# A change to a kernel

A Trainium2 kernel in Tile for eight cores. Each change is traced through the code before it is run; then its result is given, and at the end why.

## The inputs

From the reference program:

~~~python
D_MODEL = 1024
BATCH = 1
SEQ = 512
DEPTH = 1
CHUNK = 64
N_MEM = 256
HEAD_DIM = 64
FOX_HEADS = 8
CHUNK_HEADS = 8
FOX_WIDTH = FOX_HEADS * HEAD_DIM
CHUNK_WIDTH = CHUNK_HEADS * HEAD_DIM
IN_COLS = 3 * FOX_WIDTH + FOX_HEADS + 3 * CHUNK_WIDTH
Q_BLOCK = 128
LEFT_CHUNKS = 8
REL_CLIP = 128
NUM_REL = CHUNK + REL_CLIP
MEM_HEADS = 4
MEM_HEAD_DIM = D_MODEL // MEM_HEADS
D_FF = -(-8 * D_MODEL // 768) * 256
EPS = 1e-6
NEG_INF = -1e30
kernel_name = "hybrid_fox_chunkrel_memxattn_block"
_drawn_inputs = setup_float32
def setup_float32(seed: int = 0) -> dict:
    key = jax.random.key(0)
    ks = jax.random.split(key, 24)
    def nrm(k, shape, scale):
        return scale * jax.random.normal(k, shape, jnp.float32)
    def gain(k, n):
        return 1.0 + nrm(k, (DEPTH, n), 0.05)
    s_d = D_MODEL ** -0.5
    w_in = jnp.concatenate([
        nrm(ks[0], (DEPTH, D_MODEL, 3 * FOX_WIDTH), s_d),
        nrm(ks[1], (DEPTH, D_MODEL, FOX_HEADS), 0.1 * s_d),
        nrm(ks[2], (DEPTH, D_MODEL, 3 * CHUNK_WIDTH), s_d),
    ], axis=-1)
    b_fgate = jnp.linspace(3.0, 7.0, FOX_HEADS)[None, :] + nrm(ks[3], (DEPTH, FOX_HEADS), 0.3)
    return {
        "x": jax.random.normal(ks[4], (BATCH, SEQ, D_MODEL), jnp.float32),
        "mem": jax.random.normal(ks[5], (BATCH, N_MEM, D_MODEL), jnp.float32),
        "g_mix_pre": gain(ks[6], D_MODEL),
        "w_in": w_in,
        "b_fgate": b_fgate,
        "rel_bias": nrm(ks[7], (DEPTH, CHUNK_HEADS, NUM_REL), 0.5),
        "g_fox_out": gain(ks[8], FOX_WIDTH),
        "g_chunk_out": gain(ks[9], CHUNK_WIDTH),
        "w_out": nrm(ks[10], (DEPTH, D_MODEL, D_MODEL), s_d),
        "g_mix_post": gain(ks[11], D_MODEL),
        "g_mem_pre": gain(ks[12], D_MODEL),
        "g_mem_kv": gain(ks[13], D_MODEL),
        "w_mem_q": nrm(ks[14], (DEPTH, D_MODEL, D_MODEL), s_d),
        "w_mem_kv": nrm(ks[15], (DEPTH, D_MODEL, 2 * D_MODEL), s_d),
        "w_mem_o": nrm(ks[16], (DEPTH, D_MODEL, D_MODEL), s_d),
        "g_mem_post": gain(ks[17], D_MODEL),
        "g_ffn_pre": gain(ks[18], D_MODEL),
        "w_gate_up": nrm(ks[19], (DEPTH, D_MODEL, 2 * D_FF), s_d),
        "w_down": nrm(ks[20], (DEPTH, D_FF, D_MODEL), D_FF ** -0.5),
        "g_ffn_post": gain(ks[21], D_MODEL),
    }
def setup_float32(seed=0):
    import zlib
    import numpy as np
    out = dict(_drawn_inputs(seed))
    spreads = {}
    factors = {}
    for name, (base, spread) in spreads.items():
        noise = np.random.default_rng([zlib.crc32(name.encode()), seed]).standard_normal(out[name].shape)
        drawn = base * np.exp(spread * noise) if base else spread * noise
        out[name] = __import__('jax').numpy.asarray(drawn.astype(out[name].dtype))
    for name, factor in factors.items():
        out[name] = (out[name] * factor).astype(out[name].dtype)
    return out
def setup_inputs():
    return {k: jnp.asarray(v).astype(jnp.bfloat16) for k, v in setup_float32(0).items()}
~~~

## The kernel

This version passes the check below. Parts that the changes do not touch are left out, as marked.

~~~python
import concourse.bass as bass
from concourse import mybir
from concourse.libnrt import PhysicalAddress, logical_to_physical_core_id
from concourse.replica_groups import get_dma_mask_from_physical
BF = mybir.dt.bfloat16
F32 = mybir.dt.float32
ACT = mybir.ActivationFunctionType
OP = mybir.AluOpType
AX = mybir.AxisListType
NEG = -1e30
EPS = 1e-6
GROUPS = [list(range(8))]
SYNC = mybir.DependencyInfo(mybir.DependencyClass.Sync, mybir.DependencyReason.DATA)
def input_shard_spec():
    return {
        "mem": (None, "hbm", None),
        "w_mem_o": (None, ("core_a", "core_b"), None),
    }
def kernel(tc, ins, outs):
    nc = tc.nc
    out = outs[0]
    V, S, T, P, G = nc.vector, nc.scalar, nc.tensor, nc.sync, nc.gpsimd
    def after(dma, inst):
        tc.add_manual_dep(dma.ins, inst.ins.name, SYNC, reason="hold a bulk load back")
    with (
        tc.manual_schedule(),
        tc.tile_pool(name="w", bufs=1) as wp,
        tc.tile_pool(name="rot", bufs=2) as rp,
        tc.tile_pool(name="att", bufs=4) as tp8,
        tc.tile_pool(name="dram", bufs=1, space=bass.MemoryType.DRAM) as dp,
        tc.tile_pool(name="psS", bufs=4, space=bass.MemoryType.PSUM) as pS,
        tc.tile_pool(name="psM", bufs=3, space=bass.MemoryType.PSUM) as pM,
        tc.tile_pool(name="psW", bufs=1, space=bass.MemoryType.PSUM) as pW,
    ):
        pools = {"S": pS, "M": pM, "W": pW}
        def ps(tag="M", shape=(128, 512), dt=F32):
            return pools[tag].tile(list(shape), dt, tag="ps" + tag, name="ps" + tag)
        ecm = tc.tile_pool(name="early", bufs=1)
        ep = ecm.__enter__()
        ident = wp.tile([128, 128], BF, name="ident")
        V.memset(ident[:], 0.0)
        fk = wp.tile([128, 2], F32, name="fk")
        V.memset(fk[:, 0:1], 1.0)
        V.memset(fk[:, 1:2], 0.0)
        ones = wp.tile([128, 512], BF, name="ones")
        V.memset(ones[:], 1.0)
        vpid = nc.vector.partition_id()
        jrev = wp.tile([128, 128], BF, name="jrev")
        V.memset(jrev[:], 0.0)
        triu = wp.tile([128, 128], BF, name="triu")
        V.memset(triu[:], 1.0)
        mk = wp.tile([128, 128], F32, name="mk")
        V.memset(mk[:], 0.0)
        onesf = wp.tile([128, 1], F32, name="onesf")
        V.memset(onesf[:], 1.0)
        epsb = {}
        for n in (512, 1024):
            epsb[n] = wp.tile([128, 1], F32, name=f"eps{n}")
            V.memset(epsb[n][:], n * EPS)
        pair = wp.tile([128, 128], F32, name="pair")
        V.memset(pair[:], 0.0)
        mfl = wp.tile([128, 256], F32, name="mfl")
        V.memset(mfl[:], 0.0)
        nlx = wp.tile([128, 8, 2, 2], BF, name="nlx")
        V.memset(nlx[:], 0.0)
        hl = wp.tile([128, 4, 64], BF, name="hl")
# ... lines 67 to 70 left out
        grow = wp.tile([64, 128], BF, name="grow")
        S.dma_start(out=grow[0:8, :], in_=ins["g_mix_pre"][0].rearrange("(k p) -> k p", p=128))
        bfb = wp.tile([128, 8], BF, name="bfb")
        S.dma_start(out=bfb[:], in_=ins["b_fgate"][0:1, :].to_broadcast([128, 8]))
        S.preload_act_table_set("natural_log_exp_and_others")
        rb = ins["rel_bias"][0]
        extd = dp.tile([2, 384], BF, name="extd")
# ... lines 78 to 82 left out
        farb = wp.tile([128, 2, 1], BF, name="farb")
# ... lines 84 to 90 left out
        def load_g(n, nm, rows=8):
            G.dma_start(out=grow[n:n + rows, :], in_=ins[nm][0].rearrange("(k p) -> k p", p=128))
# ... lines 93 to 96 left out
        hank = wp.tile([128, 2, 256], BF, name="hank")
# ... lines 98 to 101 left out
        gkrow = wp.tile([8, 128], BF, name="gkrow")
# ... lines 103 to 105 left out
        xt = [ep.tile([128, 1024], BF, name=f"x{i}") for i in range(4)]
        win = ins["w_in"][0].rearrange("(k p) c -> p k c", p=128)
        wf = wp.tile([128, 8, 2], BF, name="wf")
        wv = ep.tile([128, 8, 128], BF, name="wv")
        wqm = ep.tile([128, 8, 128], BF, name="wqm")
        wkm = ep.tile([128, 8, 128], BF, name="wkm")
        mem = ep.tile([128, 1024], BF, name="mem")
# ... lines 113 to 116 left out
        P.dma_start(out=wf[:], in_=win[:, :, bass.ds((pid % 4) * 2 + 1536, 2)])
        P.dma_start(out=xt[3][:], in_=x[384:512, :])
        P.dma_start(out=wqm[:], in_=win[:, :, bass.ds(cb, 128)])
        after(P.dma_start(out=wkm[:], in_=win[:, :, bass.ds(cb + 512, 128)]), gate0)
        after(P.dma_start(out=wv[:], in_=win[:, :, bass.ds(cb + 1024, 128)]), gate1)
        P.dma_start(out=mem[:], in_=ins["mem"][0])
        hd = pid // 2
        wkv = ins["w_mem_kv"][0].rearrange("(k p) c -> p k c", p=128)
        wk = ep.tile([128, 8, 256], BF, name="wk")
        wvm = ep.tile([128, 8, 256], BF, name="wvm")
        wo = ep.tile([128, 2, 1024], BF, name="wo")
        wqf = wp.tile([128, 8, 1024], BF, name="wqf")
        wqr = ins["w_mem_q"][0].rearrange("(k p) c -> p k c", p=128)
        P.dma_start(out=wk[:], in_=wkv[:, :, bass.ds(hd * 256, 256)])
        P.dma_start(out=wvm[:], in_=wkv[:, :, bass.ds(hd * 256 + 1024, 256)])
        P.dma_start(out=wo[:], in_=ins["w_mem_o"][0].rearrange("(k p) c -> p k c", p=128))
        wout = wp.tile([128, 8, 1024], BF, name="wout")
# ... lines 134 to 137 left out
        def warm(dep, n):
            w = ps("W")
            for _ in range(n):
                T.matmul(w[0:dep.shape[-1], :], lhsT=dep, rhs=ones[:], start=True, stop=True)
        def isqrt(o, i, n):
            S.activation(out=o, in_=i, func=ACT.Ln, bias=epsb[n][:])
            return S.activation(out=o, in_=o, func=ACT.Exp, scale=-0.5)
        warm(ones[:, 0:128], 3)
        gT = wp.tile([128, 56], F32, name="gT")
        gmix, gpo, gmp, gmpo, gfpre, goc = [gT[:, 8 * n:8 * n + 8] for n in range(6)]
        gps = ps("M", (128, 1024), BF)
        T.transpose(gps[:, 0:8], grow[0:8, :], ident[0:8, 0:8])
        V.tensor_scalar(out=gmix, in0=gps[:, 0:8], scalar1=32.0, scalar2=None, op0=OP.mult)
        flag = wp.tile([128, 1], F32, name="flag")
        nflag = wp.tile([128, 1], F32, name="nflag")
        negf = wp.tile([128, 1], F32, name="negf")
        bff = wp.tile([128, 2], F32, name="bff")
        V.tensor_copy(flag[:], fk[:, bass.ds(vpid // 4, 1)])
        V.tensor_scalar(out=nflag[:], in0=flag[:], scalar1=-1.0, scalar2=1.0, op0=OP.mult, op1=OP.add)
        V.tensor_scalar(out=negf[:], in0=flag[:], scalar1=-1.0, scalar2=None, op0=OP.mult)
        hT = ep.tile([128, 8, 512], BF, name="hT")
        ss = wp.tile([128, 4], F32, name="ss")
        rx = wp.tile([128, 4], F32, name="rx")
        def xpose(i, ks):
            t = ps("S", (128, 1024), BF)
            for k in ks:
                T.transpose(t[:, k * 128:k * 128 + 128], xt[i][:, k * 128:k * 128 + 128], ident[:])
            return t
        def xout(i, t, ks):
            k0, n = ks[0], len(ks)
            V.tensor_copy(hT[:, k0:k0 + n, i * 128:i * 128 + 128], t[:, k0 * 128:k0 * 128 + n * 128].rearrange("p (a b) -> p a b", a=n))
        fps = ps("M")
        def gate_mm(i):
            for k in range(8):
                T.matmul(fps[:, 2 * i:2 * i + 2], lhsT=hT[:, k, i * 128:i * 128 + 128], rhs=wf[:, k, :], start=(k == 0), stop=(k == 7))
        for i in range(4):
            junk = rp.tile([128, 1024], BF, name="junk")
            S.activation(out=junk[:], in_=xt[i][:], func=ACT.Square, accum_out=ss[:, i:i + 1])
        for i in range(3):
# ... lines 177 to 179 left out
            if i == 1:
                V.tensor_copy(bff[:], bfb[:, bass.ds((vpid % 4) * 2, 2)])
                V.tensor_scalar(out=mfl[:, 0:128], in0=mk[:], scalar1=flag[:], scalar2=None, op0=OP.mult)
        V.tensor_tensor(out=wf[:], in0=wf[:], in1=gmix.unsqueeze(2).to_broadcast([128, 8, 2]), op=OP.mult)
        t0 = xpose(3, range(4))
        t1 = xpose(3, range(4, 8))
        xout(3, t0, range(4))
        xout(3, t1, range(4, 8))
        for i in range(3):
            gate_mm(i)
        isqrt(rx[:], ss[:], 1024)
        gate_mm(3)
        mss = wp.tile([128, 1], F32, name="mss")
        mr = wp.tile([128, 1], F32, name="mr")
        mT = ep.tile([128, 8, 128], BF, name="mT")
        kvT = ep.tile([128, 4, 128], BF, name="kvT")
        bm = wp.tile([128, 1024], BF, name="bm")
        def mem_t():
            t = ps("M", (128, 1024), BF)
            for k in range(8):
                T.transpose(t[:, k * 128:k * 128 + 128], mem[:, k * 128:k * 128 + 128], ident[:])
            S.copy(mT[:].rearrange("p a b -> p (a b)"), t[:])
        qT = wp.tile([128, 512], BF, name="qT")
        kT = wp.tile([128, 512], BF, name="kT")
        def scale_v(w, ks):
            for k in ks:
                V.tensor_scalar(out=w[:, k, :], in0=w[:, k, :], scalar1=gmix[:, k:k + 1], scalar2=None, op0=OP.mult)
        def scale_s(w, ks):
            for k in ks:
                S.activation(out=w[:, k, :], in_=w[:, k, :], func=ACT.Copy, scale=gmix[:, k:k + 1])
        qp, kp = ps("S"), ps("S")
        def q_mm(k):
            T.matmul(qp[:], lhsT=wqm[:, k, :], rhs=hT[:, k, :], start=(k == 0), stop=(k == 7))
        def k_mm(k):
            T.matmul(kp[:], lhsT=wkm[:, k, :], rhs=hT[:, k, :], start=(k == 0), stop=(k == 7))
        rhl = wp.tile([128, 2, 4], BF, name="rhl")
        fl = wp.tile([128, 4, 2], F32, name="fl")
        z = wp.tile([128, 4, 2], F32, name="z")
        az = wp.tile([128, 4, 2], F32, name="az")
        lz = wp.tile([128, 4, 2], F32, name="lz")
        nl = wp.tile([128, 4, 2], F32, name="nl")
        scale_v(wqm, (0, 1, 2))
        V.tensor_tensor(out=fl[:], in0=fps[:, 0:8].rearrange("p (a b) -> p a b", a=4), in1=rx[:].unsqueeze(2).to_broadcast([128, 4, 2]), op=OP.mult)
        V.tensor_tensor(out=z[:], in0=fl[:], in1=bff[:].unsqueeze(1).to_broadcast([128, 4, 2]), op=OP.add)
        V.scalar_tensor_tensor(out=az[:], in0=z[:], scalar=-1.0, in1=z[:], op0=OP.mult, op1=OP.max)
        V.tensor_copy(rhl[:, 0, :], rx[:])
        V.tensor_tensor(out=rhl[:, 1, :], in0=rx[:], in1=rhl[:, 0, :], op=OP.subtract)
        scale_v(wqm, (3,))
        scale_s(wqm, (4, 5))
        S.activation(out=lz[:], in_=az[:], func=ACT.Exp, scale=-1.0)
        S.activation(out=lz[:], in_=lz[:], func=ACT.Ln, bias=onesf[:, 0:1])
# ... lines 231 to 233 left out
        rbp = ps("M")
        for i in range(4):
            for b in range(2):
                T.matmul(rbp[:, i * 128:i * 128 + 128], lhsT=rhl[:, b, i:i + 1].to_broadcast([128, 128]), rhs=ident[:], start=(b == 0), stop=(b == 1))
        rbc = wp.tile([128, 512], F32, name="rbc")
        S.copy(rbc[:], rbp[:])
        for k in (3, 6, 7):
            q_mm(k)
        V.scalar_tensor_tensor(out=nl[:], in0=z[:], scalar=0.0, in1=lz[:], op0=OP.min, op1=OP.subtract)
        V.tensor_scalar(out=nlx[:, 4:8, 0, :], in0=nl[:], scalar1=negf[:], scalar2=None, op0=OP.mult)
        V.scalar_tensor_tensor(out=nlx[:, 4:8, 1, :], in0=nl[:], scalar=negf[:], in1=nlx[:, 4:8, 0, :], op0=OP.mult, op1=OP.subtract)
        cps = ps("M")
        for j in range(4):
            T.matmul(cps[:, 0:16], lhsT=triu[:] if j == 0 else ones[:, 0:128], rhs=nlx[:, 4 - j:8 - j, :, :], start=(j == 0), stop=(j == 3))
        scale_v(wkm, range(4))
        scale_s(wkm, range(4, 8))
        c2 = cps[:, 0:16].rearrange("p (a b h) -> p a b h", a=4, b=2)
        c3 = wp.tile([128, 4, 2], F32, name="c3")
        hlv = hl[:].rearrange("p a (h b) -> p a h b", h=2)
        V.tensor_copy(c3[:], c2[:, :, 0, :])
        V.tensor_tensor(out=c3[:], in0=c2[:, :, 1, :], in1=c3[:], op=OP.add)
        V.tensor_copy(hlv[:, :, :, 0], c3[:])
        V.tensor_tensor(out=hlv[:, :, :, 1], in0=c3[:], in1=hlv[:, :, :, 0], op=OP.subtract)
        nfar = wp.tile([128, 2], F32, name="nfar")
        G.tensor_scalar(out=nfar[:], in0=farb[:].rearrange("p a b -> p (a b)"), scalar1=nflag[:], scalar2=-1.0, op0=OP.mult, op1=OP.mult)
        mfh = wp.tile([128, 2, 256], F32, name="mfh")
# ... lines 260 to 262 left out
        vv = wp.tile([128, 4, 128], BF, name="vv")
        vts = {}
        def vproj(i):
            if i % 2 == 0:
                vts[i // 2] = ps("M" if i == 0 else "W")
            vt = vts[i // 2]
            for k in range(8):
                T.matmul(vt[:, (i % 2) * 128:(i % 2) * 128 + 128], lhsT=hT[:, k, i * 128:i * 128 + 128], rhs=wv[:, k, :], start=(k == 0), stop=(k == 7))
        def vout(e):
            vt = vts[e // 2]
            if e == 0:
                for i in range(2):
                    S.activation(out=vv[:, i, :], in_=vt[:, i * 128:i * 128 + 128], func=ACT.Copy, scale=rx[:, i:i + 1])
            else:
                return V.tensor_tensor(out=vv[:, 2:4, :], in0=vt[:, 0:256].rearrange("p (a b) -> p a b", a=2), in1=rx[:, 2:4].unsqueeze(2).to_broadcast([128, 2, 128]), op=OP.mult)
        scale_v(wv, range(4))
        G.tensor_tensor(out=wv[:, 4:8, :], in0=wv[:, 4:8, :], in1=gmix[:, 4:8].unsqueeze(2).to_broadcast([128, 4, 128]), op=OP.mult)
        for k in (0, 4, 1, 5):
            k_mm(k)
        rps = ps("M")
        for i in range(4):
            T.matmul(rps[0:64, i * 128:i * 128 + 128], lhsT=hl[:, i, :], rhs=ident[:], start=True, stop=True)
        crow = wp.tile([64, 512], BF, name="crow")
        S.copy(crow[:], rps[0:64, :])
        bps = ps("M")
        T.matmul(bps[:], lhsT=jrev[:], rhs=hank[:].rearrange("p a b -> p (a b)"), start=True, stop=True)
        for k in (2, 6, 3, 7):
            k_mm(k)
        vproj(0)
        V.scalar_tensor_tensor(out=qT[:], in0=qp[:], scalar=0.125, in1=rbc[:], op0=OP.mult, op1=OP.mult)
        biasT = wp.tile([128, 2, 256], BF, name="biasT")
        V.scalar_tensor_tensor(out=biasT[:].rearrange("p a b -> p (a b)"), in0=bps[:], scalar=nflag[:], in1=mfh[:].rearrange("p a b -> p (a b)"), op0=OP.mult, op1=OP.add)
        V.tensor_tensor(out=kT[:], in0=kp[:], in1=rbc[:], op=OP.mult)
        mj = rp.tile([128, 1024], BF, name="junk")
        S.activation(out=mj[:], in_=mem[:], func=ACT.Square, accum_out=mss[:])
        isqrt(mr[:], mss[:], 1024)
        mem_t()
        mhl = wp.tile([128, 2], BF, name="mhl")
        V.tensor_copy(mhl[:, 0:1], mr[:])
        V.tensor_tensor(out=mhl[:, 1:2], in0=mr[:], in1=mhl[:, 0:1], op=OP.subtract)
        gps2 = ps("W", (128, 1024), BF)
        T.transpose(gps2[:, 0:8], gkrow[:], ident[0:8, 0:8])
        gkv = wp.tile([128, 8], F32, name="gkv")
        V.tensor_scalar(out=gkv[:], in0=gps2[:, 0:8], scalar1=32.0, scalar2=None, op0=OP.mult)
        xTo = wp.tile([128, 512], BF, name="xTo")
        G.tensor_copy(xTo[:].rearrange("p (a b) -> p a b", a=8), hT[:, :, bass.ds(gpid * 64, 64)])
        gprow = wp.tile([1, 1024], BF, name="gprow")
# ... lines 310 to 313 left out
        def scale_kv(w, k0, n):
            G.tensor_tensor(out=w[:, k0:k0 + n, :], in0=w[:, k0:k0 + n, :], in1=gkv[:, k0:k0 + n].unsqueeze(2).to_broadcast([128, n, 256]), op=OP.mult)
        scale_kv(wk, 0, 8)
        scale_kv(wvm, 0, 8)
        gm16 = wp.tile([128, 8], F32, name="gm16")
        oT = wp.tile([128, 512], BF, name="oT")
        banks, sps, pes, pts, rzs = {}, {}, {}, {}, {}
        def scores(i):
# ... lines 322 to 325 left out
                banks[i] = [ps("M" if i == 1 else "S") for _ in range(2)]
                sp = [b[:, 0:w] for b in banks[i]]
            for h in range(2):
                T.matmul(sp[h], lhsT=ones[32 * h:32 * h + 2, 0:128], rhs=crow[32 * h:32 * h + 2, 0:w], start=True, stop=True, skip_group_check=True)
            for h in range(2):
                hp = slice(64 * h, 64 * h + 64)
                T.matmul(sp[h], lhsT=qT[hp, q0:w], rhs=kT[hp, 0:w], start=False, stop=True, skip_group_check=True)
            for h in range(2):
                if i > 0:
                    T.matmul(sp[h][:, q0 - 128:q0], lhsT=biasT[:, h, 128:256], rhs=ident[:], start=False, stop=True, skip_group_check=True)
                T.matmul(sp[h][:, q0:w], lhsT=biasT[:, h, 0:128], rhs=ident[:], start=False, stop=True, skip_group_check=True)
            sps[i] = sp
        nms = {}
        def nmax(i):
            sp = sps[i]
            nms[i] = tp8.tile([128, 2], F32, name="nm")
            for h in range(2):
                V.tensor_reduce(out=nms[i][:, h:h + 1], in_=sp[h], axis=AX.X, op=OP.max, negate=True)
        def softmax(i):
            sp, w = sps[i], (i + 1) * 128
            if i not in nms:
                nmax(i)
            zs = tp8.tile([128, 2], F32, name="zs")
            pe = [tp8.tile([128, 512], BF, name=f"pe{h}") for h in range(2)]
            for h in range(2):
                S.activation(out=pe[h][:, 0:w], in_=sp[h], func=ACT.Exp, bias=nms[i][:, h:h + 1], accum_out=zs[:, h:h + 1])
            pes[i] = (pe, zs)
        def zrec(i):
            rz = tp8.tile([128, 2], BF, name="rz")
            with nc.allow_low_precision(reason="the factor is rounded like the probabilities it scales"):
                V.reciprocal(out=rz[:], in_=pes[i][1][:])
            rzs[i] = rz
        def flip(i):
            w = (i + 1) * 128
            pt = tp8.tile([128, 2, 512], BF, name="pt")
            t = ps("S", (128, 1024), BF)
            for h in range(2):
                for j in range(i + 1):
                    cs = slice(h * w + j * 128, h * w + j * 128 + 128)
                    T.transpose(t[:, cs], pes[i][0][h][:, j * 128:j * 128 + 128], ident[:])
            pts[i] = (pt, t)
        def flip_out(i):
            w = (i + 1) * 128
            pt, t = pts[i]
            V.tensor_copy(pt[:, :, 0:w], t[:, 0:2 * w].rearrange("p (a b) -> p a b", a=2))
        zts = {}
        def zbc(i0):
            t = ps("M")
            for i in (i0, i0 + 1):
                for h in range(2):
                    T.matmul(t[64 * h:64 * h + 64, (i - i0) * 128:(i - i0) * 128 + 128], lhsT=rzs[i][:, h:h + 1].to_broadcast([128, 64]), rhs=ident[:], start=True, stop=True)
            if i0 == 0:
                for b in range(2):
                    T.matmul(t[:, 256:384], lhsT=mhl[:, b:b + 1].to_broadcast([128, 128]), rhs=ident[:], start=(b == 0), stop=(b == 1))
            zts[i0] = t
        def zout(i0):
            rzb = wp.tile([128, 384], F32, name=f"rzb{i0}")
            n = 256 if i0 else 384
            S.copy(rzb[:, 0:n], zts[i0][:, 0:n])
            zts[i0] = rzb
        def pv(i):
            q0, w = i * 128, (i + 1) * 128
            o = ps("S")
            for j in range(i + 1):
                for h in range(2):
                    T.matmul(o[64 * h:64 * h + 64, 0:128], lhsT=vv[:, j, 64 * h:64 * h + 64], rhs=pts[i][0][:, h, j * 128:j * 128 + 128], start=(j == 0), stop=(j == i))
            c = (i % 2) * 128
            return V.tensor_tensor(out=oT[:, q0:w], in0=o[:, 0:128], in1=zts[i - i % 2][:, c:c + 128], op=OP.mult)
        def mem_kv(s):
            t = ps("M")
            for d in range(2):
                for k in range(8):
                    T.matmul(t[:, d * 128:d * 128 + 128], lhsT=(wk, wvm)[s][:, k, d * 128:d * 128 + 128], rhs=mT[:, k, :], start=(k == 0), stop=(k == 7))
            return t
        def mem_kv_out(s, t):
            o = kvT[:, 2 * s:2 * s + 2, :]
            if s == 0:
                V.tensor_tensor(out=o, in0=t[:, 0:256].rearrange("p (a b) -> p a b", a=2), in1=zts[0][:, 256:384].unsqueeze(1).to_broadcast([128, 2, 128]), op=OP.mult)
            else:
                S.copy(o.rearrange("p a b -> p (a b)"), t[:, 0:256])
        def mem_b(n):
            t = ps("M")
            for d in range(2):
                T.matmul(t[:], lhsT=kvT[:, 2 + d, :], rhs=wo[:, d, n * 512:n * 512 + 512], start=(d == 0), stop=(d == 1))
            return t
        def mem_bout(n, t, eng):
            o = bm[:, n * 512:n * 512 + 512]
            if eng is V:
                return V.tensor_scalar(out=o, in0=t[:], scalar1=mr[:], scalar2=None, op0=OP.mult)
            return S.activation(out=o, in_=t[:], func=ACT.Copy, scale=mr[:])
        orecv = wp.tile([128, 8, 64], BF, name="orecv")
        with tc.collective(replica_groups=GROUPS, shared_outs=[orecv[:]], sems=1) as cc:
# ... lines 418 to 426 left out
            softmax(1)
            softmax(0)
            zrec(3)
            flip(3)
            flip_out(3)
            flip(2)
            flip_out(2)
            zrec(2)
            vproj(2)
            flip(1)
            zrec(1)
            flip_out(1)
            vproj(3)
            flip(0)
            zrec(0)
            flip_out(0)
            vout(0)
            gate3 = vout(2)
            zbc(2)
            zout(2)
            pv(3)
            zbc(0)
            zout(0)
            pv(2)
            pv(1)
            gate2 = pv(0)
            for ks, gate in ((slice(0, 1), gate3), (slice(1, 4), gate2), (slice(4, 8), gate2)):
                after(P.dma_start(out=wqf[:, ks, :], in_=wqr[:, ks, :]), gate)
            inc = cc.remote_dma_broadcast_einops(orecv[:], oT[:].rearrange("p (s f) -> p s f", s=8), remote_sem=sem, rearrange="R p S f -> S p R f")
            gps3 = ps("W", (128, 1024), BF)
            T.transpose(gps3[:, 0:48], grow[0:48, :], ident[0:48, 0:48])
            V.tensor_scalar(out=goc, in0=gps3[:, 40:48], scalar1=float(512 ** 0.5), scalar2=None, op0=OP.mult)
            mem_kv_out(0, mem_kv(0))
            V.tensor_scalar(out=gT[:, 8:40], in0=gps3[:, 8:40], scalar1=32.0, scalar2=None, op0=OP.mult)
            V.tensor_scalar(out=gm16[:], in0=gmp, scalar1=1.0 / 16, scalar2=None, op0=OP.mult)
            gc16 = wp.tile([128, 8], F32, name="gc16")
            V.tensor_tensor(out=gc16[:], in0=gm16[:], in1=gpo, op=OP.mult)
            cc.wait_inc(sem, inc, acquire=[orecv[:]])
        kall = wp.tile([128, 8, 2, 128], BF, name="kall")
        ball = [wp.tile([128, 8, 768 - 512 * n], BF, name=f"ball{n}") for n in range(2)]
        def r8(ap):
            return ap.rearrange("p (a b) -> p a b", a=8)
        def gb(g):
            return g.unsqueeze(2).to_broadcast([128, 8, 64])
        def rstd(src_sq, name, dt=F32):
            t = ps("M")
            for k in range(8):
                T.matmul(t[:, 0:64], lhsT=ones[:, 0:128], rhs=src_sq[:, k * 64:k * 64 + 64], start=(k == 0), stop=(k == 7))
            l = rp.tile([128, 64], F32, name="rstdl")
            S.activation(out=l[:], in_=t[:, 0:64], func=ACT.Ln, bias=epsb[1024][:])
            r = wp.tile([128, 64], dt, name=name)
            S.activation(out=r[:], in_=l[:], func=ACT.Exp, scale=-0.5)
            return r
        def rbb(r):
            return r[:].unsqueeze(1).to_broadcast([128, 8, 64])
        def half(ap, b):
            return ap[:, b * 256:b * 256 + 256].rearrange("p (a b) -> p a b", a=4)
        def h4(ap):
            return ap.rearrange("p (a b) -> p a b", a=4)
        def gb4(g, b):
            return g[:, 4 * b:4 * b + 4].unsqueeze(2).to_broadcast([128, 4, 64])
        def rb4(r):
            return r[:].unsqueeze(1).to_broadcast([128, 4, 64])
        of = orecv[:].rearrange("p a b -> p (a b)")
        with tc.collective(replica_groups=GROUPS, shared_outs=[kall[:], ball[0][:], ball[1][:]], sems=3, stream="w") as cc:
            inck = cc.remote_dma_broadcast_einops(kall[:].rearrange("p r k s -> p r (k s)"), kvT[:, 0:2, :].rearrange("p k s -> p (k s)"), remote_sem=cc.sems[0], repeat="R p f -> S p R f")
            osq = wp.tile([128, 512], BF, name="post_sq")
            og = rp.tile([128, 512], BF, name="tmpa")
            for b in range(2):
                S.activation(out=osq[:, 256 * b:256 * b + 256], in_=of[:, 256 * b:256 * b + 256], func=ACT.Square)
                V.tensor_tensor(out=half(og, b), in0=orecv[:, 4 * b:4 * b + 4, :], in1=gb4(goc, b), op=OP.mult)
            xg16 = wp.tile([128, 512], BF, name="xg16")
            G.tensor_tensor(out=r8(xg16[:]), in0=r8(xTo[:]), in1=gb(gm16[:]), op=OP.mult)
            t = ps("M")
            for k in range(8):
                T.matmul(t[:, (k // 4) * 64:(k // 4) * 64 + 64], lhsT=ones[:, 0:128], rhs=osq[:, k * 64:k * 64 + 64], start=(k % 4 == 0), stop=(k % 4 == 3))
            ro = wp.tile([128, 128], F32, name="ro")
            isqrt(ro[:], t[:, 0:128], 512)
            mx2 = {}
            for b in range(2):
                for g in range(2):
                    mx2[b, g] = ps("S")
                    for c in range(4):
                        for k in range(4 * g, 4 * g + 4):
                            T.matmul(mx2[b, g][:, c * 64:c * 64 + 64], lhsT=wout[:, k, (4 * b + c) * 128:(4 * b + c) * 128 + 128], rhs=og[:, k * 64:k * 64 + 64], start=(k == 4 * g), stop=(k == 4 * g + 3))
            mixp = [rp.tile([128, 512], BF, name="tmpb") for _ in range(2)]
            mix = wp.tile([128, 512], BF, name="mix")
            sq = wp.tile([128, 512], BF, name="post_sq")
            ygm = wp.tile([128, 512], BF, name="post_ygm")
            for b in range(2):
                for g in range(2):
                    V.tensor_tensor(out=half(mixp[g], b), in0=h4(mx2[b, g][:, 0:256]), in1=ro[:, g * 64:g * 64 + 64].unsqueeze(1).to_broadcast([128, 4, 64]), op=OP.mult)
                bs = slice(256 * b, 256 * b + 256)
                V.tensor_tensor(out=mix[:, bs], in0=mixp[0][:, bs], in1=mixp[1][:, bs], op=OP.add)
                S.activation(out=sq[:, bs], in_=mix[:, bs], func=ACT.Square)
            for b in range(2):
                V.tensor_tensor(out=half(ygm, b), in0=half(mix, b), in1=gb4(gc16, b), op=OP.mult)
            mem_kv_out(1, mem_kv(1))
            r1 = rstd(sq, "p1r", BF)
            mem_bout(0, mem_b(0), S)
            bcopy = mem_bout(1, mem_b(1), S)
            incb = [cc.remote_dma_broadcast_einops(ball[n][:], bm[:, cs], remote_sem=cc.sems[1 + n], repeat="R p f -> S p R f") for n, cs in ((0, slice(0, 768)), (1, slice(768, 1024)))]
            gpp = ps("M")
            for q in range(4):
                T.matmul(gpp[32 * q:32 * q + 32, 0:256], lhsT=ones[0:1, 0:32], rhs=gprow[:, 256 * q:256 * q + 256], start=True, stop=True, tile_position=(0, 32 * q))
            gpost = wp.tile([128, 256], BF, name="gpost")
            S.activation(out=gpost[:], in_=gpp[:, 0:256], func=ACT.Copy, scale=32.0)
            xm = wp.tile([128, 512], BF, name="xm")
            for b in range(2):
                V.tensor_tensor(out=half(ygm, b), in0=half(ygm, b), in1=rb4(r1), op=OP.mult)
            for b in range(2):
                V.tensor_tensor(out=half(xm, b), in0=half(ygm, b), in1=half(xg16, b), op=OP.add)
            qm = [ps("S"), ps("S")]
            for b in range(2):
                for e in range(8):
                    for k in range(4 * b, 4 * b + 4):
                        T.matmul(qm[e // 4][:, (e % 4) * 64:(e % 4) * 64 + 64], lhsT=wqf[:, k, e * 128:e * 128 + 128], rhs=xm[:, k * 64:k * 64 + 64],
                                 start=(k == 0 and e % 4 == 0), stop=True, skip_group_check=True)
            yg = wp.tile([128, 512], BF, name="post_yg")
            for b in range(2):
                V.tensor_tensor(out=half(yg, b), in0=half(mix, b), in1=gb4(gpo, b), op=OP.mult)
            V.tensor_tensor(out=r8(yg[:]), in0=r8(yg[:]), in1=rbb(r1), op=OP.mult)
            x1 = wp.tile([128, 512], BF, name="p1x")
            V.tensor_tensor(out=x1[:], in0=yg[:], in1=xTo[:], op=OP.add)
            cc.wait_inc(cc.sems[0], inck, acquire=[kall[:]])
            for n in range(2):
                cc.wait_inc(cc.sems[1 + n], incb[n], acquire=[ball[n][:]])
        ecm.__exit__(None, None, None)
        lcm = tc.tile_pool(name="late", bufs=1, reuse_waits="tile")
        lp = lcm.__enter__()
        wg = lp.tile([128, 8, 352], BF, name="wg")
        wu = lp.tile([128, 8, 352], BF, name="wu")
        wd = lp.tile([128, 3, 1024], BF, name="wd")
        wdr = ins["w_down"][0]
        hold = P.dma_start(out=wg[:, 0:4, :], in_=wgu[:, 0:4, bass.ds(pid * 352, 352)])
        after(hold, bcopy)
        P.dma_start(out=wu[:, 0:4, :], in_=wgu[:, 0:4, bass.ds(pid * 352 + 2816, 352)])
        gcomb = wp.tile([128, 8], F32, name="gcomb")
        G.tensor_tensor(out=gcomb[:], in0=gmpo, in1=gfpre, op=OP.mult)
        x1g = wp.tile([128, 512], BF, name="x1g")
        G.tensor_tensor(out=r8(x1g[:]), in0=r8(x1[:]), in1=gb(gfpre), op=OP.mult)
        x1q = wp.tile([128, 512], BF, name="post_sq")
        V.tensor_tensor(out=x1q[:], in0=x1[:], in1=x1[:], op=OP.mult)
        qmT = wp.tile([128, 8, 64], BF, name="qmT")
        S.copy(qmT[:, 0:4, :].rearrange("p a b -> p (a b)"), qm[0][:, 0:256])
        V.tensor_copy(qmT[:, 4:8, :].rearrange("p a b -> p (a b)"), qm[1][:, 0:256])
        sc = [ps("S"), ps("S")]
        r2p = ps("M")
        for k in range(8):
            for h in range(2):
                T.matmul(r2p[64 * h:64 * h + 64, 0:1], lhsT=x1q[:, k * 64:k * 64 + 64], rhs=ones[:, 0:1], start=(k == 0), stop=(k == 7))
        for a in range(2):
            for d in range(2):
                for h in range(2):
                    T.matmul(sc[a][64 * h:64 * h + 64, 0:256], lhsT=qmT[:, (2 * h + a) * 2 + d, :], rhs=kall[:, 4 * h + 2 * a:4 * h + 2 * a + 2, d, :],
                             start=(d == 0), stop=(d == 1))
        warm(x1q[:, 0:128], 4)
        r2 = wp.tile([128, 1], F32, name="r2")
        isqrt(r2[:], r2p[:, 0:1], 1024)
        mx = wp.tile([128, 2], F32, name="mx")
        nb = wp.tile([128, 2], F32, name="nb")
        zz = wp.tile([128, 2], F32, name="zz")
        pe = rp.tile([128, 512], BF, name="tmpa")
        pn = rp.tile([128, 512], BF, name="tmpb")
        rzz = wp.tile([128, 2], F32, name="rzz")
        ptp = [ps("M", (128, 1024), BF) for _ in range(2)]
        pT = wp.tile([128, 4, 128], BF, name="pT")
        for a in range(2):
            V.tensor_reduce(out=mx[:, a:a + 1], in_=sc[a][:, 0:256], axis=AX.X, op=OP.max, negate=True)
            V.tensor_scalar(out=nb[:, a:a + 1], in0=mx[:, a:a + 1], scalar1=r2[:], scalar2=None, op0=OP.mult)
            S.activation(out=pe[:, a * 256:a * 256 + 256], in_=sc[a][:, 0:256], func=ACT.Exp, scale=r2[:], bias=nb[:, a:a + 1], accum_out=zz[:, a:a + 1])
        for a in range(2):
            cs = slice(a * 256, a * 256 + 256)
            V.reciprocal(out=rzz[:, a:a + 1], in_=zz[:, a:a + 1])
            V.tensor_scalar(out=pn[:, cs], in0=pe[:, cs], scalar1=rzz[:, a:a + 1], scalar2=None, op0=OP.mult)
            for b in range(2):
                T.transpose(ptp[a][:, b * 128:b * 128 + 128], pn[:, (2 * a + b) * 128:(2 * a + b) * 128 + 128], ident[:])
        for a in range(2):
            V.tensor_copy(pT[:, 2 * a:2 * a + 2, :].rearrange("p a b -> p (a b)"), ptp[a][:, 0:256])
        ca = [ps("S"), ps("S")]
        for a, cr in ((0, range(4)), (1, range(4)), (0, (4, 5)), (1, (4, 5)), (0, (6, 7)), (1, (6, 7))):
            for c in cr:
                for b in (2 * a, 2 * a + 1):
                    for h in range(2):
                        T.matmul(ca[c // 4][:, (c % 4) * 64:(c % 4) * 64 + 64], lhsT=ball[c // 6][:, b + 4 * h, (c % 6) * 128:(c % 6) * 128 + 128], rhs=pT[:, b, 64 * h:64 * h + 64],
                                 start=(a == 0 and c % 4 == 0 and b == 0 and h == 0), stop=True, skip_group_check=True)
        hA = [lp.tile([128, 8, 128], BF, name=f"hA{i}") for i in range(2)]
        hB = lp.tile([128, 8, 256], BF, name="hB")
        r3a = lp.tile([128, 8, 64], F32, name="r3a")
        r3f = r3a[:].rearrange("p a b -> p (a b)")
        act = lp.tile([128, 3, 512], BF, name="act")
        ht = [(hA[k // 2], k % 2) for k in range(4)] + [(hB, k) for k in range(4)]
        accs = {}
        def gu(t3, which, k0, k1=8):
            if k0 == 0:
                accs[t3, which] = ps("S")
            a, w = accs[t3, which], (wg, wu)[which]
            for k in range(k0, k1):
                T.matmul(a[:], lhsT=w[:, k, t3 * 128:t3 * 128 + 128], rhs=ht[k][0][:, :, ht[k][1] * 64:ht[k][1] * 64 + 64], start=(k == 0), stop=(k == 7))
        def rem64():
            a = ps("M")
            for k in range(8):
                for which in range(2):
                    T.matmul(a[64 * which:64 * which + 64, :], lhsT=(wg, wu)[which][:, k, 256:320], rhs=ht[k][0][:, :, ht[k][1] * 64:ht[k][1] * 64 + 64],
                             start=(k == 0), stop=(k == 7), tile_position=(0, 64 * which))
            return a
        def rem32():
            a = ps("M")
            for k in range(8):
                for j in range(4):
                    T.matmul(a[32 * j:32 * j + 32, 0:256], lhsT=(wg, wu)[j % 2][:, k, 320:352], rhs=ht[k][0][:, j // 2 * 4:j // 2 * 4 + 4, ht[k][1] * 64:ht[k][1] * 64 + 64],
                             start=(k == 0), stop=(k == 7), tile_position=(0, 32 * j))
            return a
        def rem64_gs(a):
            gs = rp.tile([128, 512], F32, name="gs")
            V.tensor_tensor(out=gs[:], in0=a[:], in1=r3f, op=OP.mult)
            sg = rp.tile([128, 512], BF, name="sg")
            S.activation(out=sg[64:128, :], in_=gs[0:64, :], func=ACT.Silu)
            return gs, sg
        def rem64_out(gs, sg):
            G.tensor_tensor(out=act[0:64, 2, :], in0=sg[64:128, :], in1=gs[64:128, :], op=OP.mult)
        def rem32_gs(a):
            gs = rp.tile([128, 512], F32, name="gs")
            for t in range(2):
                hp = slice(64 * t, 64 * t + 64)
                V.tensor_tensor(out=gs[hp, 0:256], in0=a[hp, 0:256], in1=r3f[hp, 256 * t:256 * t + 256], op=OP.mult)
            sg = rp.tile([128, 512], BF, name="sg")
            for t in range(2):
                S.activation(out=sg[64 * t + 32:64 * t + 64, 0:256], in_=gs[64 * t:64 * t + 32, 0:256], func=ACT.Silu)
            return gs, sg
        def rem32_out(gs, sg):
            for t in range(2):
                up = slice(64 * t + 32, 64 * t + 64)
                V.tensor_tensor(out=act[64:96, 2, 256 * t:256 * t + 256], in0=sg[up, 0:256], in1=gs[up, 0:256], op=OP.mult)
        def gate_out(t3):
            gs = rp.tile([128, 512], F32, name="gs")
            g_ = V.tensor_tensor(out=gs[:], in0=accs[t3, 0][:], in1=r3f, op=OP.mult)
            sg = rp.tile([128, 512], BF, name="sg")
            S.activation(out=sg[:], in_=gs[:], func=ACT.Silu)
            sr = rp.tile([128, 512], F32, name="sr")
            G.tensor_tensor(out=sr[:], in0=sg[:], in1=r3f, op=OP.mult)
            return sr, g_
        def up_out(t3, sr):
            V.tensor_tensor(out=act[:, t3, :], in0=accs[t3, 1][:], in1=sr[:], op=OP.mult)
        with tc.collective(replica_groups=GROUPS, shared_outs=[hA[0][:], hA[1][:], hB[:], r3a[:]], sems=4) as cc:
            sq = wp.tile([128, 512], BF, name="post_sq")
            ygg = wp.tile([128, 512], BF, name="post_yg")
            for b in range(2):
                S.activation(out=sq[:, b * 256:b * 256 + 256], in_=ca[b][:, 0:256], func=ACT.Square)
                V.tensor_tensor(out=half(ygg, b), in0=h4(ca[b][:, 0:256]), in1=gb4(gcomb, b), op=OP.mult)
            rr = rstd(sq, "p2r", BF)
            warm(sq[:, 0:128], 6)
            xg = rp.tile([128, 512], BF, name="tmpa")
            incs = []
            us = [rp.tile([128, 256], BF, name=f"hu{b}") for b in range(2)]
            for b in range(2):
                V.tensor_tensor(out=h4(us[b][:]), in0=half(ygg, b), in1=rb4(rr), op=OP.mult)
            for i, (dst, c0, c1) in enumerate(((hA[0], 0, 128), (hA[1], 128, 256), (hB, 256, 512))):
                b = c0 // 256
                xlast = V.tensor_tensor(out=xg[:, c0:c1], in0=us[b][:, c0 - 256 * b:c1 - 256 * b], in1=x1g[:, c0:c1], op=OP.add)
                incs.append(cc.remote_dma_broadcast_einops(dst[:], xg[:, c0:c1], remote_sem=cc.sems[i], repeat="R p f -> S p R f"))
            after(P.dma_start(out=wg[:, 4:8, :], in_=wgu[:, 4:8, bass.ds(pid * 352, 352)]), xlast)
            P.dma_start(out=wu[:, 4:8, :], in_=wgu[:, 4:8, bass.ds(pid * 352 + 2816, 352)])
            yg = wp.tile([128, 512], BF, name="post_u")
            for b in range(2):
                V.tensor_tensor(out=half(yg, b), in0=h4(ca[b][:, 0:256]), in1=gb4(gmpo, b), op=OP.mult)
            V.tensor_tensor(out=r8(yg[:]), in0=r8(yg[:]), in1=rbb(rr), op=OP.mult)
            x2 = wp.tile([128, 512], BF, name="p2x")
            V.tensor_tensor(out=x2[:], in0=yg[:], in1=x1[:], op=OP.add)
            x2q = wp.tile([128, 512], BF, name="post_sq")
            V.tensor_tensor(out=x2q[:], in0=x2[:], in1=x2[:], op=OP.mult)
            warm(xg[:, 0:128], 2)
            xb = ps("M", (128, 1024), BF)
# ... lines 700 to 703 left out
            x2r = lp.tile([128, 512], BF, name="x2r")
# ... lines 705 to 707 left out
            r3 = rstd(x2q, "r3")
            S.copy(x2r[:], xb[:, 0:512])
            S.preload_act_table_set("silu_and_others")
            incs.append(cc.remote_dma_broadcast_einops(r3a[:], r3[:], remote_sem=cc.sems[3], repeat="R p f -> S p R f"))
# ... lines 712 to 718 left out
        sr0, gate4 = gate_out(0)
        after(P.dma_start(out=wd[:, 0:2, :], in_=wdr[bass.ds(pid * 352, 256), :].rearrange("(k p) c -> p k c", p=128)), gate4)
        P.dma_start(out=wd[0:96, 2, :], in_=wdr[bass.ds(pid * 352 + 256, 96), :])
        gu(1, 0, 4)
# ... lines 723 to 735 left out
        precs = [lp.tile([128, 8, 4 if i < 3 else 2, 32], BF, name=f"prec{i}") for i in range(5)]
        fall = [lp.tile([128, 8, 256], BF, name=f"fall{i}") for i in range(2)]
        ov = out[0].rearrange("(r h t) (q c) -> h q t r c", r=8, h=2, q=4)
        with tc.collective(replica_groups=GROUPS, shared_outs=[p_[:] for p_ in precs] + [f_[:] for f_ in fall], sems=7) as cc:
            incs = []
            def down_mm(t, c, e, th, t3s):
                for t3 in t3s:
                    n = 128 if t3 < 2 else 96
                    T.matmul(t[:, e * 256:e * 256 + 256], lhsT=wd[0:n, t3, c * 128:c * 128 + 128], rhs=actv[0:n, t3, :, th * 32:th * 32 + 32],
                             start=(t3 == 0 and e == 0), stop=True, skip_group_check=True)
            def down(th, pc):
                parts = [lp.tile([128, 8, n_, 32], BF, name=f"part{th}{pc}{j}") for j, n_ in enumerate((2, 2) if th == 1 and pc == 1 else (4,))]
                first, last = th == 0 and pc == 0, th == 1 and pc == 1
                groups = [(0, 1), (2,), (3,)] if last else [(0, 1), (2, 3)]
                ts = [ps("S") for _ in groups]
# ... lines 751 to 755 left out
                for n, (t, qs) in enumerate(zip(ts, groups)):
# ... lines 757 to 760 left out
                    if n == 1:
                        S.copy(o, tv)
                    else:
                        V.tensor_copy(o, tv)
                    if last and n != 1:
                        send(3 + n // 2, parts[n // 2][:])
                if not last:
                    send(th * 2 + pc, parts[0][:])
            def send(i, p_):
                incs.append(cc.remote_dma_broadcast_einops(precs[i][:].rearrange("p r b f -> p r (b f)"), p_.rearrange("p s b f -> p s (b f)"), remote_sem=cc.sems[i], rearrange="R p S f -> S p R f"))
            def reduce(th, pc):
                y = ps("M")
                for qs in ((0, 1), (2, 3)) if th == 1 and pc == 1 else (range(4),):
                    for r in range(8):
                        for q in qs:
                            src = precs[3 + q // 2][:, r, q % 2, :] if th == 1 and pc == 1 else precs[th * 2 + pc][:, r, q, :]
                            T.matmul(y[32 * q:32 * q + 32, 0:128], lhsT=src, rhs=ident[:], start=(r == 0), stop=(r == 7), tile_position=(0, 32 * q))
                return y
            fins = {}
            def final_a(y, th, pc):
                if pc == 0:
                    fins[th] = (rp.tile([128, 2], F32, name="yss"), rp.tile([128, 256], F32, name="yg"), ps("S"))
                yss, yg, yp = fins[th]
                yj = rp.tile([128, 128], BF, name="yj")
                S.activation(out=yj[:], in_=y[:, 0:128], func=ACT.Square, accum_out=yss[:, pc:pc + 1])
                V.tensor_tensor(out=yg[:, pc * 128:pc * 128 + 128], in0=y[:, 0:128], in1=gpost[:, pc * 128:pc * 128 + 128], op=OP.mult)
            def pair_sum(th, pc):
                yss, yg, yp = fins[th]
                T.matmul(yp[:, 0:1], lhsT=pair[:], rhs=yss[:, pc:pc + 1], start=(pc == 0), stop=(pc == 1))
# ... lines 790 to 803 left out
            def final_b(th):
                yss, yg, yp = fins[th]
                yr = rp.tile([128, 1], F32, name="yr")
                isqrt(yr[:], yp[:, 0:1], 1024)
                fin = rp.tile([128, 256], BF, name="fin")
                V.scalar_tensor_tensor(out=fin[:], in0=yg[:], scalar=yr[:], in1=x2r[:, th * 256:th * 256 + 256], op0=OP.mult, op1=OP.add)
                return fin
# ... lines 811 to 833 left out
~~~

## The check

Each version is built for the chip and then run in the instruction-level simulator with its race detector on. The run must end, and the outputs must be finite and agree with the reference within bounds. A version can fail by a data race, a semaphore race, a deadlock, NaN or inf, wrong values, a read of memory that it has not written, or a refusal by the build. The simulator fills memory that was never written with NaN and refuses most reads of bytes that still belong to an earlier tile. Tile gives a tile its slot at its first write; tiles of one tag take their slots in the order in which the code first writes them, while other ready work may be reordered; a deadlock over slots is found when the kernel is built.

## Change 1, to the kernel above

~~~diff
--- before.py
+++ after.py
@@ -367,7 +367,7 @@
         def flip_out(i):
             w = (i + 1) * 128
             pt, t = pts[i]
-            V.tensor_copy(pt[:, :, 0:w], t[:, 0:2 * w].rearrange("p (a b) -> p a b", a=2))
+            return V.tensor_copy(pt[:, :, 0:w], t[:, 0:2 * w].rearrange("p (a b) -> p a b", a=2))
         zts = {}
         def zbc(i0):
             t = ps("M")
@@ -439,19 +439,20 @@
             vproj(3)
             flip(0)
             zrec(0)
-            flip_out(0)
+            gate3 = flip_out(0)
             vout(0)
-            gate3 = vout(2)
+            vout(2)
             zbc(2)
             zout(2)
             pv(3)
             zbc(0)
             zout(0)
             pv(2)
-            pv(1)
-            gate2 = pv(0)
-            for ks, gate in ((slice(0, 1), gate3), (slice(1, 4), gate2), (slice(4, 8), gate2)):
-                after(P.dma_start(out=wqf[:, ks, :], in_=wqr[:, ks, :]), gate)
+            gate2 = pv(1)
+            pv(0)
+            for ks, cs, gate in ((slice(0, 1), slice(0, 1024), gate3), (slice(1, 2), slice(0, 512), gate3), (slice(1, 2), slice(512, 1024), gate2),
+                                 (slice(2, 4), slice(0, 1024), gate2), (slice(4, 8), slice(0, 1024), gate2)):
+                after(P.dma_start(out=wqf[:, ks, cs], in_=wqr[:, ks, cs]), gate)
             inc = cc.remote_dma_broadcast_einops(orecv[:], oT[:].rearrange("p (s f) -> p s f", s=8), remote_sem=sem, rearrange="R p S f -> S p R f")
             gps3 = ps("W", (128, 1024), BF)
             T.transpose(gps3[:, 0:48], grow[0:48, :], ident[0:48, 0:48])
@@ -521,6 +522,9 @@
                 S.activation(out=sq[:, bs], in_=mix[:, bs], func=ACT.Square)
             for b in range(2):
                 V.tensor_tensor(out=half(ygm, b), in0=half(mix, b), in1=gb4(gc16, b), op=OP.mult)
+            yg = wp.tile([128, 512], BF, name="post_yg")
+            for b in range(2):
+                V.tensor_tensor(out=half(yg, b), in0=half(mix, b), in1=gb4(gpo, b), op=OP.mult)
             mem_kv_out(1, mem_kv(1))
             r1 = rstd(sq, "p1r", BF)
             mem_bout(0, mem_b(0), S)
@@ -537,17 +541,25 @@
             for b in range(2):
                 V.tensor_tensor(out=half(xm, b), in0=half(ygm, b), in1=half(xg16, b), op=OP.add)
             qm = [ps("S"), ps("S")]
-            for b in range(2):
-                for e in range(8):
-                    for k in range(4 * b, 4 * b + 4):
-                        T.matmul(qm[e // 4][:, (e % 4) * 64:(e % 4) * 64 + 64], lhsT=wqf[:, k, e * 128:e * 128 + 128], rhs=xm[:, k * 64:k * 64 + 64],
-                                 start=(k == 0 and e % 4 == 0), stop=True, skip_group_check=True)
-            yg = wp.tile([128, 512], BF, name="post_yg")
-            for b in range(2):
-                V.tensor_tensor(out=half(yg, b), in0=half(mix, b), in1=gb4(gpo, b), op=OP.mult)
+            def q_proj(b, a):
+                for h in range(2):
+                    for d in range(2):
+                        e = (2 * h + a) * 2 + d
+                        for k in range(4 * b, 4 * b + 4):
+                            T.matmul(qm[a][:, (2 * h + d) * 64:(2 * h + d) * 64 + 64], lhsT=wqf[:, k, e * 128:e * 128 + 128], rhs=xm[:, k * 64:k * 64 + 64],
+                                     start=(k == 0 and h == 0 and d == 0), stop=True, skip_group_check=True)
+            q_proj(0, 0)
+            q_proj(0, 1)
+            q_proj(1, 0)
             V.tensor_tensor(out=r8(yg[:]), in0=r8(yg[:]), in1=rbb(r1), op=OP.mult)
             x1 = wp.tile([128, 512], BF, name="p1x")
             V.tensor_tensor(out=x1[:], in0=yg[:], in1=xTo[:], op=OP.add)
+            x1q = wp.tile([128, 512], BF, name="post_sq")
+            V.tensor_tensor(out=x1q[:], in0=x1[:], in1=x1[:], op=OP.mult)
+            r2p = ps("M")
+            for k in range(8):
+                T.matmul(r2p[:, 0:1], lhsT=x1q[:, k * 64:k * 64 + 64].unsqueeze(1).to_broadcast([128, 2, 64]), rhs=ones[:, 0:1], start=(k == 0), stop=(k == 7))
+            q_proj(1, 1)
             cc.wait_inc(cc.sems[0], inck, acquire=[kall[:]])
             for n in range(2):
                 cc.wait_inc(cc.sems[1 + n], incb[n], acquire=[ball[n][:]])
@@ -565,24 +577,21 @@
         G.tensor_tensor(out=gcomb[:], in0=gmpo, in1=gfpre, op=OP.mult)
         x1g = wp.tile([128, 512], BF, name="x1g")
         G.tensor_tensor(out=r8(x1g[:]), in0=r8(x1[:]), in1=gb(gfpre), op=OP.mult)
-        x1q = wp.tile([128, 512], BF, name="post_sq")
-        V.tensor_tensor(out=x1q[:], in0=x1[:], in1=x1[:], op=OP.mult)
         qmT = wp.tile([128, 8, 64], BF, name="qmT")
-        S.copy(qmT[:, 0:4, :].rearrange("p a b -> p (a b)"), qm[0][:, 0:256])
-        V.tensor_copy(qmT[:, 4:8, :].rearrange("p a b -> p (a b)"), qm[1][:, 0:256])
+        qv = qmT[:].rearrange("p (h a d) t -> p a h d t", h=2, a=2)
+        def q_copy(eng, a):
+            eng(qv[:, a], qm[a][:, 0:256].rearrange("p (h d t) -> p h d t", h=2, d=2))
+        q_copy(V.tensor_copy, 0)
+        r2 = wp.tile([128, 1], F32, name="r2")
+        isqrt(r2[:], r2p[:, 0:1], 1024)
+        q_copy(S.copy, 1)
         sc = [ps("S"), ps("S")]
-        r2p = ps("M")
-        for k in range(8):
-            for h in range(2):
-                T.matmul(r2p[64 * h:64 * h + 64, 0:1], lhsT=x1q[:, k * 64:k * 64 + 64], rhs=ones[:, 0:1], start=(k == 0), stop=(k == 7))
         for a in range(2):
             for d in range(2):
                 for h in range(2):
                     T.matmul(sc[a][64 * h:64 * h + 64, 0:256], lhsT=qmT[:, (2 * h + a) * 2 + d, :], rhs=kall[:, 4 * h + 2 * a:4 * h + 2 * a + 2, d, :],
                              start=(d == 0), stop=(d == 1))
         warm(x1q[:, 0:128], 4)
-        r2 = wp.tile([128, 1], F32, name="r2")
-        isqrt(r2[:], r2p[:, 0:1], 1024)
         mx = wp.tile([128, 2], F32, name="mx")
         nb = wp.tile([128, 2], F32, name="nb")
         zz = wp.tile([128, 2], F32, name="zz")
~~~

### Trace

1. The hunks in order.
 - `flip_out` now returns its `V.tensor_copy`.
 - Gates: `gate3` becomes `flip_out(0)` and `gate2` becomes `pv(1)`. The `wqf` load becomes five DMAs, with k=1 cut at column 512.
 - `yg` (tag `post_yg`) and its two multiplies by `gpo` move above `mem_kv_out(1, ...)`.
 - The query projection becomes `q_proj(b, a)`, with its columns of `qm` regrouped. `x1q` (tag `post_sq`) and `r2p` (tag `psM`) move into the second collective, and `r2p` is formed by one matmul per k with a broadcast `lhsT`.
 - `qmT` is filled through the view `qv`; `r2` is computed earlier.

2. Does the five-way load still fill `wqf`? The slices are k=0 columns 0:1024; k=1 columns 0:512; k=1 columns 512:1024; k=2,3 full; k=4..7 full. Together that is all 8 x 1024 columns, each once. Source and destination use the same `ks, cs`, so k=1 column 700 comes from `wqr[:, 1, 700]`. `wqf` is in `wp`, not in `early`, and holds no earlier tile's bytes. Tile derives the read-after-write waits: the matmul at k=1, e=3 reads columns 384:512 and needs the second DMA; e=4 reads 512:640 and needs the third. No slice of `lhsT` straddles the cut, and none is left unwritten.

3. Can the new gates be None or close a cycle? `flip_out` now has `return`, so `gate3.ins` exists. `pv` already returns its `V.tensor_tensor`. Both are traced before the DMAs. The SP queue waits on the copy of flip 0 and then on `pv(1)`, and neither Vector instruction needs `wqf`. Both gates precede the ones they replace in Vector's order, so SP waits for less than before. The load may now overlap more traffic, which is a matter of time. `vout(2)` and `pv(0)` still run; only their return values are dropped.

4. Moved `yg`. It reads `mix`, written by the `mixp` adds just above, and `gpo`, part of `gT[:, 8:40]`, written in the first collective. `post_yg` has one slot, whose first printed tile is this one; `ygg` comes later in both versions. Between the initial write and `yg *= r1` no printed line writes `post_yg`. The in-place multiply still follows `r1`.

5. Do the accumulation flags of `q_proj` survive two banks and interleaved regions? Take a=0, bank `qm[0]`.
 - First trip, b=0, h=0, d=0, k=0: start is true and columns 0:64 are written; the Trainium skill's PSUM page says this clears the bits of the whole bank over the written quadrants. M is 128, so all four quadrants are covered. k=1..3 add.
 - h=0, d=1, k=0: start is false, columns 64:128 have clear bits, so the matmul overwrites and sets; k=1..3 add. The same holds for h=1 at columns 128:192 and 192:256.
 - b=1: k runs 4..7, so start is never true and every write adds.
 `qm[1]` has its own start in `q_proj(0, 1)`. No second start lands in an open bank. Each region receives k=0..7 once.

6. Does the relabelling reach the right heads? `e = (2h+a)*2+d = 4h+2a+d`. For a=1, h=1, d=0, e=6, stored in `qm[1]` columns 128:192. `qv` splits the 8 rows of `qmT` as `(h a d)`, strides 4, 2, 1 rows, so `qv[:, 1]` at h=1, d=0 is row 6. The scores read `qmT[:, (2 * h + a) * 2 + d, :]`, row 6 again. For a=0, h=0, d=1: row 1, columns 64:128, e=1. The two copies write rows {0,1,4,5} and {2,3,6,7}, so all eight are written before the scores. Source and destination are both [128, 2, 2, 64]; three free dimensions fit the 4-D pattern. Partitions stay in dim 0.

7. Bank conflicts: Vector may read `qm[0]` while TensorE is in `q_proj(1, 1)`. That writes `qm[1]`, another live tile, and two live PSUM tiles never share a bank. `q_copy(S.copy, 1)` waits for its last writer. `sc` takes the other two of the four `psS` slots, those of `mx2`, released by the `mixp` reads. `ca` then takes the `qm` slots after both copies. The order of first writes in `psS` (`mx2`, `qm[0]`, `qm[1]`, `sc`, `ca`) is as before.

8. `r2p` as a matmul. Previously two matmuls per k wrote partitions 0:64 and 64:128 with the same 64 columns of `x1q`. Now `lhsT` is [128, 2, 64] with step 0 on the middle dimension: 128 stationary columns, partition 64h+t holding token t. Output `r2p[:, 0:1]` is [128, 1], matching. Start at k=0 only, one group, one column. The values are those of before. Legality: the operand is SBUF bf16, with partitions in dim 0, and later dims are element steps. A zero-step stationary operand appears in `rhl[:, b, i:i + 1].to_broadcast([128, 128])`. Whether the builder accepts three dimensions in `lhsT` is not shown by a printed line; the SBUF page describes an operand as one start address with step and count pairs in a 4-D layout, which leaves room for it. A small doubt remains here.

9. `x1q` and tag `post_sq`, one slot: `osq`, `sq`, `x1q`, later `sq`, `x2q`. The write of `x1q` waits for readers of the previous `sq`, the `rstd` matmuls of `r1`. These precede the projection on TensorE and wait on nothing later, so no cycle. `r2p` on TensorE waits for Vector's `x1q`, which needs `r1`, `yg`, `xTo`; none of them needs `q_proj`. `warm(x1q[:, 0:128], 4)` still follows the write.

10. `psM`, three slots: after `gpp` the next tile was `r2p`, then `ptp`; that order is unchanged. `r2p` now may wait for the tile three back, `mem_b(0)`, whose reader is a ScalarE copy issued earlier. `isqrt(r2[:], ...)` reads `r2p` after k=7, uses Ln and Exp with the loaded set, and precedes `q_copy(S.copy, 1)`, which waits only on TensorE. No engine waits on a later instruction of its own.

11. Collective: the moved instructions touch `wp` tiles, not `kall` or `ball`, and the three `wait_inc` calls with their semaphores stand untouched. No moved read touches an `early` tile after its release.

12. Weighing: no race, stale read or wrong index was found. The riskiest new accesses are the three-dimensional broadcast `lhsT` of `r2p`, supported by the matching 128-row output, and the regrouped `qm` columns, closed by `qv`'s `(h a d)` split agreeing with `e`. A refusal by the build over that operand is the leading residual risk. The forecast is a pass.

Verdict before the run: it passes the check (chance of passing: 85 in 100).

### Result

The version was refused by the build.

~~~text
AssertionError: matmul: the stationary operand (lhsT) lowers to [[512, 128], [0, 2], [1, 64]], which must be a [K, M] pattern with exactly one free dimension (got 3 dims including the partition dim); slice or rearrange lhsT so its free dims merge (the compiler back end: "RHS AP can only have one free dimension")
~~~

## Trying a fix

Step 8 named this doubt: it took a three-dimensional stationary operand as probably legal. The message's [[512, 128], [0, 2], [1, 64]] is the `x1q` operand of `r2p`, two free dimensions where one is allowed. A repair has to form both 64-partition halves of `r2p` with single-free-dimension operands, as the replaced pair of matmuls did.

~~~diff
--- before.py
+++ after.py
@@ -559,5 +559,6 @@
             r2p = ps("M")
             for k in range(8):
-                T.matmul(r2p[:, 0:1], lhsT=x1q[:, k * 64:k * 64 + 64].unsqueeze(1).to_broadcast([128, 2, 64]), rhs=ones[:, 0:1], start=(k == 0), stop=(k == 7))
+                for h in range(2):
+                    T.matmul(r2p[64 * h:64 * h + 64, 0:1], lhsT=x1q[:, k * 64:k * 64 + 64], rhs=ones[:, 0:1], start=(k == 0), stop=(k == 7))
             q_proj(1, 1)
             cc.wait_inc(cc.sems[0], inck, acquire=[kall[:]])
~~~

Each `lhsT` is now one run of 64 columns, the form used before the change. The two halves lie in different quadrants, so the start of one does not clear the other, and all 128 rows are written before `isqrt` reads them. The early place of `r2p` and the rest of the change stay. The remaining risk is a second fault hidden by the refusal, for instance the four-dimensional `qv` copies or a slot order; the trace found none. Chance of passing: 88 in 100.

The patched version passed the check.

The run confirms that the two half-width matmuls per k build and that the version passes; the patched version was not run on a chip. The patch cures the fault for the check. It gives up only the single broadcast matmul, so eight matmuls become sixteen again, while `r2p` keeps its early place. The `qv` copies, the gates and the regrouped `qm` passed together with it; no run tested them alone.

## Why change 1 failed

The message gives the rule that decides the case: a stationary operand must be a [K, M] pattern with exactly one free dimension. A count of 2 at step 0 in front of 64 elements of step 1 cannot merge into one step and count, and 128 columns that match the 128 output rows do not help. Before the change, each matmul of the pair took the plain 64-column slice, and the output slice chose the half.

On a chip. The build refuses this version, so no program exists and nothing reaches a chip.

The trace in hindsight. Step 8 went wrong. It saw the three-dimensional `lhsT` and asked whether the builder accepts it, then let it through because the SBUF page's operand layout "leaves room for it". That page says what an operand's encoding can hold; that is no evidence that the builder accepts every such pattern as a stationary operand.

The precedent it cited, `rhl[:, b, i:i + 1].to_broadcast([128, 128])`, has one free dimension of step 0, so it shows that a zero step is accepted and nothing about two free dimensions. The printed stationary operands of `T.matmul` in the kernel before the change all come down to one free dimension: slices such as `wqf[:, k, e * 128:e * 128 + 128]`, or single-element broadcasts. Patterns with several free dimensions that do not merge appear only as `rhs`, as in `kall[:, 4 * h + 2 * a:4 * h + 2 * a + 2, d, :]`.

Step 12 did name this operand as the leading residual risk, yet called it "supported by the matching 128-row output", which bears on the number of columns and not on their pattern, and the chance stayed at 85. The rest of the change is as it was in the patched version, which passed.

To carry over. When a change gives a matmul a new `lhsT`, write out its step and count pairs and see that the free dimensions merge into one; a broadcast placed in front of a slice of several elements does not merge. A one-element broadcast or a multi-dimensional `rhs` is no precedent for it.
